# A change to a kernel

A Trainium2 kernel in raw Bass. Each change is traced through the code before it is run; then its result is given, and at the end why.

## The inputs

From the reference program:

~~~python
D_MODEL = 1024
BATCH = 1
SEQ = 256
DEPTH = 1
SSD_INNER = D_MODEL
SSD_HEAD_DIM = 64
SSD_HEADS = SSD_INNER // SSD_HEAD_DIM
SSD_GROUPS = 4
SSD_STATE = 128
SSD_CHUNK = 128
SSD_CONV = 4
SSD_BC = SSD_GROUPS * SSD_STATE
SSD_CONV_CH = SSD_INNER + 2 * SSD_BC
DT_MIN = 0.001
DT_MAX = 0.1
ATT_HEAD_DIM = 64
ATT_HEADS = D_MODEL // 128
ATT_INNER = ATT_HEADS * ATT_HEAD_DIM
Q_BLOCK = 128
N_GROUPS = 4
EXPERTS_PER_GROUP = 4
N_EXPERTS = N_GROUPS * EXPERTS_PER_GROUP
TOP_K = 2
EXPERT_FF = D_MODEL // 2
IN_SIZES = (SSD_INNER, SSD_CONV_CH, SSD_HEADS, ATT_INNER, ATT_INNER, ATT_INNER, ATT_HEADS, D_MODEL, D_MODEL)
N_IN = sum(IN_SIZES)
N_MOD = 6
DEEPNORM_ALPHA = (2 * DEPTH) ** 0.25
DEEPNORM_BETA = (8 * DEPTH) ** -0.25
LN_EPS = 1e-5
DEPTH_2 = 2
HEAD_DIM = 64
ROPE_THETA = 10000.0
NORM_EPS = 1e-6
QUERY_BLOCK = 128
N_MEM = 256
SWA_HEADS = 8
SWA_KV_HEADS = 2
SWA_WINDOW = 128
NSA_HEADS = 8
NSA_KV_GROUPS = 2
NSA_CMP_BLOCK = 32
NSA_CMP_STRIDE = 16
NSA_SEL_BLOCK = 64
def setup_inputs(seed=0):
    out = dict(first_inputs(seed))
    for name, value in second_inputs(seed + 1).items():
        if name != "x":
            out[name + "_2"] = value
    return out
def setup_inputs(seed=0):
    import zlib
    import numpy as np
    out = dict(_drawn_inputs(seed))
    spreads = {}
    factors = {'b_mod': 3.553,
     'conv_b': 5.441,
     'd_skip': 3.688,
     'ssd_norm_w': 4.55,
     'b_router_group': 6.046,
     'b_router_expert': 8.0,
     'swa_sinks_2': 3.651,
     'nsa_pe_k_2': 8.0,
     'mla_q_norm_2': 3.851,
     'norm_xattn_2': 3.464}
    for name, (base, spread) in spreads.items():
        noise = np.random.default_rng([zlib.crc32(name.encode()), seed]).standard_normal(out[name].shape)
        drawn = base * np.exp(spread * noise) if base else spread * noise
        out[name] = jnp.asarray(drawn.astype(out[name].dtype))
    for name, factor in factors.items():
        out[name] = (out[name] * factor).astype(out[name].dtype)
    return out
~~~

## The kernel

This version passes the check below. Parts that the changes do not touch are left out, as marked.

~~~python
# ... lines 1 to 3 stand in the diff
from concourse import mybir
F32 = mybir.dt.float32
F32R = mybir.dt.float32r
I32 = mybir.dt.int32
ALU = mybir.AluOpType
ACT = mybir.ActivationFunctionType
AX_X = mybir.AxisListType.X
P = 128
SEQ = 256
TB = SEQ // P
D = 1024
# ... lines 15 to 19 left out
SSD_HEADS, SSD_P, SSD_GROUPS, SSD_N = 16, 64, 4, 128
SSD_R = SSD_HEADS // SSD_GROUPS
CONV_TILES = (D + 2 * SSD_GROUPS * SSD_N) // P
CONV_K = 4
FOX_HEADS = 8
OFF_Z, OFF_XBC, OFF_DT, OFF_Q, OFF_K, OFF_V, OFF_F, OFF_GS, OFF_GA = (
    int(v) for v in np.cumsum([0, D, CONV_TILES * P, SSD_HEADS, 512, 512, 512, FOX_HEADS, D]))
# ... lines 27 to 36 left out
HEADS, HD = 8, 64
# ... lines 38 to 40 left out
MLA_Q, MLA_KV, MLA_QK, MLA_ROPE = 384, 256, 96, 32
XH, XD = 4, 128
# ... lines 43 to 55 left out
    def __init__(self, ap, full, free, given=0):
        self.ap, self.full, self.free, self.given = ap, full, free, given
        self.start, self.per, self.uses, self.total = {}, {}, {}, given
    def begin(self, part, per_round):
        self.part, self.start[part], self.per[part], self.uses[part] = part, self.total, per_round, {}
# ... lines 61 to 69 left out
    def nth(self, part, name, rnd=0):
        return self.start[part] + rnd * self.per[part] + self.uses[part][rnd if part == "layer" else 0].index(name) + 1
# ... lines 72 to 76 left out
    def done(self, ins):
        ins.then_inc(self.sem, 1)
        self.n += 1
    def settle(self):
        self.eng.wait_ge(self.sem, self.base + self.rnd * self.per + self.n)
# ... lines 82 to 88 left out
        for part, (rounds, names) in parts.items():
# ... lines 90 to 92 left out
    def at(self, part, name, rnd=0):
# ... lines 94 to 97 left out
MOD_CHUNKS = [f"mod{i}" for i in range(6 * D // HALF)]
# ... lines 99 to 121 left out
    done = sum(GATE_PARTS_AT[:n])
# ... lines 123 to 125 left out
FIRST_SPLIT = [f"xbc{i}" for i in range(4)] + ["q", "k", "v", "z0", "z1", "ga0", "ga1"]
# ... lines 127 to 137 left out
def heads_of(step):
    return 2 if step[0] == "x" else 4
# ... lines 140 to 150 left out
    place, at, landed = {}, 0, [0] * SLOTS
    for part, (rounds, names) in PARTS.items():
# ... lines 153 to 169 left out
def two_blocks(nc, t, out):
    with ExitStack() as ctx, nc.allow_non_contiguous_dma(reason="small vectors turned onto partitions"):
# ... lines 172 to 175 left out
        ring_at = -(-nc.sbuf_base // 32) * 32
        ring = sb("ring", [P, SLOTS, SLOT])
        x_rows = sb("x_rows", [P, TB, D])
        h_rows_at = -(-nc.sbuf_base // 32) * 32
        h_rows = sb("h_rows", [P, TB, D])
# ... lines 181 to 186 stand in the diff
        cmp_mask = sb("cmp_mask", [P, TB, CMP])
        head_of = sb("head_of", [P, HEADS])
        half_power = sb("half_power", [P, TB])
# ... lines 190 to 196 left out
        c_col = sb("c_col", [P, KD])
        c_act = sb("c_act", [P, KD])
        conv_col = sb("conv_col", [P, CONV_TILES * (CONV_K + 1) + KD])
# ... lines 200 to 205 stand in the diff
        route_b = sb("route_b", [P, N_GROUPS + N_EXPERTS])
        rt = sb("rt", [P, TB, N_GROUPS + N_EXPERTS])
        rt_s = sb("rt_s", [P, 24, TB, PER_GROUP])
# ... lines 209 to 221 left out
        neg_max = sb("neg_max", [P, 2, HEADS])
        den = sb("den", [P, 4, HEADS])
        rden = sb("rden", [P, 2, HEADS])
        sink_neg = sb("sink_neg", [P, HEADS])
        sink_e = sb("sink_e", [P, 4, HEADS])
        branch_g = sb("branch_g", [P, TB, HEADS * 3])
# ... lines 228 to 231 left out
        cmp_hv = sb("cmp_hv", [HD, 2, HEADS // 2, CMP])
        cmp_k = sb("cmp_k", [P, 2 * CMP])
        strip_head = sb("strip_head", [P, 1])
        arena_at = -(-nc.sbuf_base // 32) * 32
# ... lines 236 to 241 stand in the diff
            assert at + n <= ARENA, (at, shape)
            v = arena[:, at:at + n]
            if len(shape) == 2:
                v = v.rearrange("p (a b) -> p a b", b=shape[1])
            elif len(shape) == 3:
                v = v.rearrange("p (a b c) -> p a b c", b=shape[1], c=shape[2])
            return v
        GATES_AT = 12 * D + CONV_TILES * (SEQ + CONV_K - 1) + TB * D
        at = 0
        mod = view(at, 6, D)
        xs = view(at, TB, SSD_HEADS, SSD_P)
# ... lines 253 to 270 left out
        at += 6 * D
        PAD = SEQ + CONV_K - 1
        BIAS_ROW = P - (len(MOD_CHUNKS) - len(MOD_FIRST)) * (HALF // P)
# ... lines 274 to 279 stand in the diff
        resid = view(at, TB, D)
        at += TB * D
        assert at == GATES_AT
# ... lines 283 to 287 left out
        x_end, cb, states = view(at, SSD_HEADS, SSD_P), view(at + 1024, TB * SSD_GROUPS, P), view(at + 2048, SSD_GROUPS, SSD_R * SSD_P)
# ... lines 289 to 300 left out
        at = 0
# ... lines 302 to 329 left out
        mla_q = view(at, TB, HEADS * MLA_QK)
        at += TB * HEADS * MLA_QK
        mla_k = view(at, TB, HEADS * MLA_QK)
        at += TB * HEADS * MLA_QK
        cmp_v = view(at, HEADS, HD)
        at += HEADS * HD
# ... lines 336 to 340 left out
        at = S_AT + 3072
# ... lines 342 to 348 left out
        def view_r(name, at, *shape):
            return nc.alloc_sbuf_tensor_at(name, [P, *shape], F32R, offset=arena_at + at * 4)
        early_places = view_r("early_w0", QT_AT + SLOT, SLOT), view_r("early_w1", QT_AT, SLOT)
        late_places = view_r("late_w0", 0, SLOT), view_r("late_w1", LAT_AT, SLOT)
        early_small = view_r("early_w2", QT_AT - 2816, SLOT // 2)
        high_w = {name: late_places[(i + 1) % 2] for i, name in enumerate(SPLIT)}
        high_w["gu1"] = view_r("gu_w", 2 * PW + KD * SEQ, SLOT)
        for rnd in range(LAYERS):
            first, second = early_places if rnd == 0 else early_places[::-1]
            third, fourth = (f"in{i}" for i in IN_ORDERS[rnd][3:5])
            high_w.update({(name, rnd): place for name, place in (("in0", first), ("in1", early_small), ("in2", second), (third, first),
                                                                  (fourth, second), ("in5", first), ("g0", second))})
        first_places = view_r("first_w0", S_AT - 2048, SLOT), view_r("first_w1", 0, SLOT)
        high_w.update({name: first_places[i % 2] for i, name in enumerate(FIRST_SPLIT)})
        first_high = view_r("first_high", 6 * D + CONV_TILES * SEQ, KD, SEQ)
        mix_high, mix_low = first_low, h_t_r
        in_proj = nc.alloc_sbuf_tensor_at("gate_w1", [P, TB, PW], F32R, offset=arena_at)
        in_gates = nc.alloc_sbuf_tensor_at("gate_w0", [P, TB, 3 * D], F32R, offset=arena_at + TB * PW * 4)
        gate_high_w = [in_gates[:, :, 5 * HALF:], in_proj[:, :, 0:HALF], in_proj[:, :, C_BQ:C_BQ + HALF], view_r("gate_w3", QT_AT - 2816 + 1024, TB, HALF)[:, :, :]]
        ROT_AT, KT_AT = QT_AT - 2816, QT_AT + 2048
        o_low = {"a": view_r("oa_low", LAT_AT - 1024, KF, SEQ), "b": view_r("ob_low", SLOT, KF, SEQ), "c": view_r("oc_low", ROT_AT, KF, SEQ)}
        o_high = {"a": view_r("oa_high", ROT_AT + 1024, KF, SEQ), "b": view_r("ob_high", KT_AT, KF, SEQ), "c": view_r("oc_high", KT_AT + 1024, KF, SEQ)}
        o_low["x"], o_high["x"] = o_low["a"], o_high["a"]
        mg_high, mem_high, hf_high = (view_r(name, v, KD, SEQ) for name, v in (("mg_high", ROT_AT), ("mem_high", KT_AT + 3072), ("hf_high", QT_AT)))
        hx_high, mem_low, h_low = view_r("hx_high", 2 * PW, KD, SEQ), view_r("mem_low", S_AT, KD, SEQ), h_t_r
        ff_high, ff_low = view_r("ff_high", KT_AT, KFF, SEQ), view_r("ff_low", TB * PW, KFF, SEQ)
# ... lines 375 to 378 left out
        S, PT = bank("s", 2, 2), bank("p", 4, 2)
# ... lines 380 to 413 left out
        sums_exp, forget_ready = sem("sums_exp"), sem("forget_ready")
        seg_exp, seg_cut, decay_ready = sem("seg_exp"), sem("seg_cut"), sem("decay_ready")
        conv_ready, xdt_ready = sem("conv_ready"), sem("xdt_ready")
# ... lines 417 to 448 left out
        def chunk(eng, part, name, rnd=0):
# ... lines 450 to 462 left out
        def _(pe):
            def claim(b, name, rnd=0):
                v = b.turn(name, rnd)
                if not (isinstance(v, int) and v == 0):
                    pe.wait_ge(b.free, v)
# ... lines 468 to 497 left out
            def product_rows(part, name, tag, lhs, w, nk, lo, n, rnd=0, last=True, blocks=range(TB), midway=None):
                for tb in blocks:
# ... lines 500 to 502 left out
                    for k in range(nk):
                        if midway is not None and tb == blocks[0] and k == nk // 2:
                            midway()
                        for i, (x, a) in enumerate(both):
                            ins = pe.matmul(b.ap[:, 0:n], x[:, k, tb * P:(tb + 1) * P], a[:, k, lo:lo + n],
                                            start=k == 0 and i == 0, stop=k == nk - 1 and i == len(both) - 1)
# ... lines 509 to 511 left out
            def product_turned(part, name, tag, rhs, w, nk, rnd=0, midway=None, second_half=None):
                for f in range(4):
# ... lines 514 to 518 left out
                    for k in range(nk):
                        if midway is not None and f == 0 and k == nk // 2:
                            midway()
                        both = passes(w, rhs)
                        for i, (a, x) in enumerate(both):
                            ins = pe.matmul(b.ap[:, (f % 2) * SEQ:(f % 2 + 1) * SEQ], a[:, k, f * P:(f + 1) * P], x[:, k, :],
                                            start=k == 0 and i == 0, stop=k == nk - 1 and i == len(both) - 1)
# ... lines 526 to 531 left out
                    product_rows(part, name, f"{name}{half}", lhs, w, KF, half * HALF, HALF, rnd, last=half == 1)
            def score_step(part, step, q, kk, rnd=0):
                kind, pp, qb = step
# ... lines 535 to 541 stand in the diff
                        ins = pe.matmul(s4[:, i, 0:nk], q[0:n, head, qb * P:(qb + 1) * P], kk[0:n, head, 0:nk], start=True, stop=True)
# ... lines 543 to 555 stand in the diff
                p4 = PT.ap[:, :].rearrange("p (i b n) -> p i b n", i=4, b=2)
                pe.wait_ge(probs.sem, probs.at(part, tag, rnd))
                claim(PT, tag, rnd)
                n = masked.parts[part].index(tag)
                for i in range(heads_of(step)):
# ... lines 561 to 563 left out
            def output_step(part, step, v, rnd=0, width=HD):
# ... lines 565 to 567 left out
                for i in range(heads_of(step)):
# ... lines 569 to 572 left out
            def attention(part, steps, q, kk, v, rnd=0, width=HD, filler=None, inner={}):
                for step in steps[:2]:
                    score_step(part, step, q, kk(step), rnd)
                for n, step in enumerate(steps):
# ... lines 577 to 579 left out
                    if n + 2 < len(steps):
                        score_step(part, steps[n + 2], q, kk(steps[n + 2]), rnd)
# ... lines 582 to 587 left out
            def modulation(i):
                name, b = MOD_CHUNKS[i], mod_bank(i)
                if i in MOD_SUMMED:
                    pe.wait_ge(mod_parts, MOD_SUMMED.index(i) + 1)
                    claim(b, name)
                    pe.matmul(b.ap[:, 0:HALF], tri[:, P:SEQ], mod_cols(i), start=True, stop=False)
                    used["first", name] = (mod_parts, lambda rnd: MOD_SUMMED.index(i) + 1)
                else:
                    w = keys(chunk(pe, "first", name), KD, HALF)
                    claim(b, name)
                    for k in range(KD):
                        pe.matmul(b.ap[:, 0:HALF], c_act[:, k:k + 1].broadcast_to([P, P]), w[:, k, :], start=k == 0, stop=False)
                    used["first", name] = (b, name)
                modulation_end(i)
            def modulation_end(i):
                b = mod_bank(i)
                for j in range(HALF // P):
                    row = BIAS_ROW + (i - len(MOD_FIRST)) * (HALF // P) + j
                    ins = pe.matmul(b.ap[:, j * P:(j + 1) * P], ident[BIAS_ROW:, row:row + 1].broadcast_to([P - BIAS_ROW, P]), stage[BIAS_ROW:, :],
                                    start=False, stop=j == HALF // P - 1)
                ins.then_inc(b.full, 1)
            def mod_strips(i):
# ... lines 610 to 612 left out
                if biased:
                    pe.wait_ge(in_small, 16)
                    pe.matmul(b.ap[0:32, 0:HALF], tri[0:1, P:P + 32], b_mod[0:1, 0, i * HALF:(i + 1) * HALF], start=True, stop=False)
                w = keys(chunk(pe, "first", name), KD, HALF)
                for k in range(KD):
                    lanes = slice(32 * (k % 4), 32 * (k % 4) + 32)
                    ins = pe.matmul(b.ap[lanes, 0:HALF], c_act[:, k:k + 1].broadcast_to([P, 32]), w[:, k, :],
# ... lines 620 to 622 left out
            def strips_sum(i):
# ... lines 624 to 627 left out
                ins = pe.matmul(b.ap[:, 0:HALF], strip_head[:, 0:1].broadcast_to([P, P]), mod_cols(i), start=True, stop=summed)
# ... lines 629 to 654 left out
                pe.wait_ge(rows.sem, rows.at("first", ("h_left", "h_right")[half]))
# ... lines 656 to 676 left out
                for tb in range(TB):
                    ins = pe.matmul(PT.ap[:, tb * HALF:tb * HALF + 24], dt_lanes[:, tb * P:(tb + 1) * P], group_sel, start=True, stop=True)
                ins.then_inc(PT.full, 1)
# ... lines 680 to 685 stand in the diff
            w = keys(high_of("xbc0", 0), KD, HALF), keys(ring_r[:, PLACE["first", "xbc0"][0], :], KD, HALF)
# ... lines 687 to 692 stand in the diff
                    product_turned("first", name, name, x, w, KD)
            modulation(8)
            def gate_half(name, tb):
# ... lines 696 to 702 stand in the diff
            turn_rows("fox", [lambda tb, k=k: fox_o[:, tb, k * P:(k + 1) * P] for k in range(KF)])
            turned("first", "fox", 2)
            product_wide("first", "att", fox_ot)
            claim(X, "sums")
            a_in = dt_a[:, 1, :, :].rearrange("p t h -> p (t h)")
            pe.matmul(X.ap[:, 0:32], tri[:, 0:P], a_in, start=True, stop=True)
            pe.matmul(X.ap[:, 32:64], tri[:, P:SEQ], a_in, start=True, stop=True).then_inc(X.full, 1)
            pe.wait_ge(conv_ready, 4)
# ... lines 711 to 714 left out
            for r in range(4):
                tb, half = divmod(r, 2)
# ... lines 717 to 727 left out
            for c in range(TB):
                for g in range(SSD_GROUPS):
                    b = G[g % 2]
                    claim(b, f"seg{c}{g}")
                    for r in range(SSD_R):
                        h = g * SSD_R + r
                        ins = pe.matmul(b.ap[:, r * P:(r + 1) * P], dt_a[:, 1, c, h:h + 1].broadcast_to([P, P]), tri[:, 0:P],
# ... lines 735 to 765 left out
                pe.wait_ge(rows.sem, rows.at("first", f"gy{tb}"))
                turn_block("gy", tb, lambda k: ssd_y[:, tb, k * P:(k + 1) * P])
            def mg_block(tb):
                pe.wait_ge(rows.sem, rows.at("first", f"mg{tb}"))
# ... lines 770 to 792 left out
                pe.wait_ge(rows.sem, rows.at("first", f"h2_{tb}"))
# ... lines 794 to 806 left out
            pe.matmul(X.ap[:, 48:48 + SLOT_TOKENS], ones, tri[:, 0:SLOT_TOKENS], start=True, stop=True).then_inc(X.full, 1)
# ... lines 808 to 904 left out
            for l in range(LAYERS):
# ... lines 906 to 939 left out
                n = HEADS * MLA_QK
                w = chunk(pe, "layer", "qb", l)[:, 0:3 * n].rearrange("p (k n) -> p k n", n=n)
                product_rows("layer", "qb", "qb0", lat_t, w, 3, 0, HALF, l, last=False)
                product_rows("layer", "qb", "qb1", lat_t, w, 3, HALF, n - HALF, l)
# ... lines 944 to 946 left out
                def pair(src, lo, i):
                    return lambda tb: src[:, tb, lo + i * P:lo + (i + 1) * P]
                pe.wait_ge(rows.sem, rows.at("layer", "twice", l))
                turn_rows("nsc", [pair(kc_twice, 0, i) for i in range(4)], l)
                pe.wait_ge(rows.sem, rows.at("layer", "swa", l))
                turn_rows("swa", [pair(swa_r, 0, i) for i in range(4)] + [lambda tb: swa_r[:, tb, 512:640]], l)
                turned("layer", "swa", 3, l)
# ... lines 954 to 966 left out
                    used["layer", name] = (G1, name)
                def mixer_scores(n):
                    step = MIXER_STEPS[n]
# ... lines 970 to 977 stand in the diff
                    elif kind in ("sel", "win"):
                        at_k = 2 + (kind == "win")
                        score_step("layer", step, qt[:, 4:8, :], kt[:, at_k:at_k + 1, :], l)
# ... lines 981 to 990 left out
                def mixer_output(n):
# ... lines 992 to 997 left out
                    elif step[0] == "mla":
                        output_step("layer", step, lambda s, i, b: mla_v[:, b, (4 * s[1] + i) * HD:(4 * s[1] + i + 1) * HD], l)
                    else:
                        at_v = {"swa": C_AV, "sel": C_VS, "win": C_VW}[step[0]]
# ... lines 1002 to 1004 left out
                turn_rows("nsr", [pair(proj, C_BQ, i) for i in range(4)], l)
                turn_rows("nsq", [pair(nsa_q, 0, i) for i in range(4)]
                          + [lambda tb: nsa_k[:, tb, 0:P], lambda tb: nsa_k[:, tb, P:2 * P]], l)
                mixer_scores(1)
                for n in range(len(MIXER_STEPS)):
# ... lines 1010 to 1015 left out
                    if n + 2 == FIRST_MLA:
                        pe.wait_ge(rows.sem, rows.at("layer", "mla_v", l))
                        turn_rows("mq", [lambda tb, h=h: mla_q[:, tb, h * MLA_QK:(h + 1) * MLA_QK] for h in range(HEADS)], l, MLA_QK)
                        turn_rows("mk", [lambda tb, h=h: mla_k[:, tb, h * MLA_QK:(h + 1) * MLA_QK] for h in range(HEADS)], l, MLA_QK)
# ... lines 1020 to 1156 left out
        def _(sync):
            last = [None] * SLOTS
            def sources(part, name, rnd):
# ... lines 1160 to 1184 left out
                w, lo, n = {"qb": ("mla_w_q_b_2", 0, HEADS * MLA_QK), "kvb": ("mla_w_kv_b_2", 0, D), "bra": ("w_br_a_2", 0, D),
# ... lines 1186 to 1300 left out
                pool.wait_ge(var_ready.sem, var_ready.at("first", name))
# ... lines 1302 to 1310 left out
        def _(act):
            st = Steps(act, act_steps)
            act.wait_ge(in_c, 16)
            act.activation(c_act[:, :], c_col[:, :], ACT.Tanh, scale=0.5).then_inc(c_tanh, 1)
# ... lines 1315 to 1320 left out
            for dst, src in ((bias24[:, 0:SSD_HEADS], "dt_bias"), (bias24[:, SSD_HEADS:], "forget_b"), (a_log_b[:, :], "a_log"),
                             (d_skip_b[:, :], "d_skip"), (route_b[:, 0:N_GROUPS], "b_router_group"), (route_b[:, N_GROUPS:], "b_router_expert")):
                act.dma_start(dst, t[src].broadcast_to([P, dst.shape[1]])).then_inc(in_vec, 16)
# ... lines 1324 to 1330 left out
            def take(part, name, dst, func=ACT.Copy, scale=1.0, rnd=0, only=range(2)):
                for i in only:
# ... lines 1333 to 1340 left out
                    act.activation(d, src, func, scale=scale if isinstance(scale, float) else scale[:, i:i + 1]).then_inc(b.free, 1)
# ... lines 1342 to 1362 left out
            def exp_step(part, step, rnd=0):
                tag, nk = step_tag(step), keys_of(step)
# ... lines 1365 to 1411 left out
            act.activation(sp[:, 1], sp[:, 1], ACT.Exp, scale=-1.0).then_inc(sp_exp, 1)
            act.wait_ge(sp_one, 1)
            act.activation(sp[:, 3], sp[:, 2], ACT.Ln).then_inc(sp_ln, 1)
# ... lines 1415 to 1426 left out
            for i in range(2):
                for tb, b in enumerate(G):
                    act.wait_ge(b.full, b.nth("first", f"z{i}"))
                    act.activation(z_silu[:, tb, i * HALF:(i + 1) * HALF], b.ap[:, :], ACT.Tanh, scale=0.5).then_inc(z_tanhed, 1)
# ... lines 1431 to 1435 left out
            def take_gate_half(name, tb):
                b, i = G[tb], int(name[2:])
                act.wait_ge(b.full, b.nth("first", name))
                act.activation(gate_ssd[:, tb, i * HALF:(i + 1) * HALF], b.ap[:, :], ACT.Tanh, scale=0.5).then_inc(b.free, 1)
# ... lines 1440 to 1444 left out
            act.wait_ge(X.free, X.nth("first", "sums"))
# ... lines 1446 to 1466 left out
            for i, name in enumerate(["ln1_g", "ln1_b", "ln2_g", "ln2_b"]):
                act.dma_start(ln_rows[:, i, :], t[name].broadcast_to([P, D])).then_inc(in_ln, 16)
# ... lines 1469 to 1481 left out
            def layer_vectors(l):
                for lo, name, n in ((G_MIX, "norm_mix_2", KD), (G_XATTN, "norm_xattn_2", KD), (G_MEM, "norm_mem_2", KD), (G_FFN, "norm_ffn_2", KD),
                                    (G_QN, "mla_q_norm_2", 3), (G_KVN, "mla_kv_norm_2", 2)):
                    act.dma_start(stage[lo:lo + n, :], t[name][l].rearrange("(t p) -> t p", p=P)).then_inc(in_layer, 16)
                for lo, name in ((G_PEK, "nsa_pe_k_2"), (G_PEV, "nsa_pe_v_2")):
                    act.dma_start(stage[lo:lo + 16, :], t[name][l].rearrange("(j a) d -> j (a d)", a=2)).then_inc(in_layer, 16)
                act.dma_start(sink_neg[:, :], t["swa_sinks_2"][l].rearrange("(a n) -> a n", a=1).broadcast_to([P, HEADS])).then_inc(in_layer, 16)
# ... lines 1489 to 1498 left out
            with act.Fori(0, n_pairs) as q:
                act.wait_ge(M0.full, M0.nth("moe", "gate", q))
                act.activation(expert_t[:, 0, :], M0.ap[:, :], ACT.Tanh, scale=0.5).then_inc(expert_tanhed, 1)
# ... lines 1502 to 1504 left out
            for l in range(LAYERS):
                def done(tag):
                    b = banks_of("layer", tag)[1]
                    return b.full, b.nth("layer", tag, l)
# ... lines 1509 to 1530 left out
                def take_in(i):
                    if i in PAIRED:
                        take("layer", f"in{i}", lambda tb: proj[:, tb, IN_AT[i]:IN_AT[i + 1]].rearrange("p (r f d) -> p f r d", f=2, d=HD),
                             scale=mix_scale[:, 0, :], rnd=l)
# ... lines 1535 to 1547 left out
                act.activation(branch_g[:, :, :], proj[:, :, C_BG:C_QA], ACT.Tanh, scale=0.5).then_inc(bg_tanhed, 1)
# ... lines 1549 to 1573 left out
                act.wait_ge(rows.sem, rows.at("layer", "swa", l))
# ... lines 1575 to 1584 left out
                def mixer_exp(n):
# ... lines 1586 to 1590 left out
                    act.activation(scores[:, n % 2, 0, 0:P], scores[:, n % 2, 0, 0:P], ACT.Exp, scale=-1.0).then_inc(probs.sem, 1)
                mixer_exp(0)
                for n, step in enumerate(MIXER_STEPS):
# ... lines 1594 to 1605 left out
                    if n == AT_CMPH:
                        act.wait_ge(X.full, X.nth("layer", "cmph", l))
                        act.activation(cmp_h[:, 0:2].rearrange("p v g n -> p (v g n)"), X.ap[0:HD, 0:4 * CMP], ACT.Tanh, scale=0.5).then_inc(cmp_tanhed, 1)
# ... lines 1609 to 1653 left out
                if l + 1 == LAYERS:
                    act.dma_start(x_gain[:, :], t["norm_final_2"].rearrange("(a n) -> a n", a=1).broadcast_to([P, D])).then_inc(in_ln, 16)
# ... lines 1656 to 1661 left out
                for c in range(KFF // 2):
                    act.wait_ge(G0.free, G0.nth("layer", f"gu{c}", l))
                    act.activation(ff_tmp[:, c % 2, :], ff_tmp[:, 4 + c % 2, :], ACT.Tanh, scale=0.5).then_inc(gate_tanhed, 1)
# ... lines 1665 to 1679 left out
        def _(dve):
# ... lines 1681 to 1683 left out
            def across(v, n):
                return v.unsqueeze(1).broadcast_to([v.shape[0], n, v.shape[1]])
# ... lines 1686 to 1691 left out
            def turned_low(tag, tiles, dst, high, rnd, gains=None, start=0):
                for k in range(start, tiles):
# ... lines 1694 to 1696 left out
                    if gains is not None:
                        ins = dve.scalar_tensor_tensor(dst[:, k, :], b.ap[:, i * SEQ:(i + 1) * SEQ], gains[:, k:k + 1],
                                                       high[:, k, :].bitcast(F32), ALU.mult, ALU.subtract)
                    elif i == 1:
                        ins = dve.tensor_tensor(dst[:, k - 1:k + 1, :], b.ap[:, :].rearrange("p (k n) -> p k n", n=SEQ),
                                                high[:, k - 1:k + 1, :].bitcast(F32), ALU.subtract)
                    if i == 1:
                        ins.then_inc(b.free, 1)
            def make_low(name, part="layer", rnd=0):
                n, slot = chunk_size(name), PLACE[part, name][0]
                dve.wait_ge(high_ready.sem, high_ready.at(part, *in_round(name, rnd)))
                dve.tensor_tensor(ring_r[:, slot, 0:n], ring[:, slot, 0:n], high_of(name, rnd)[:, 0:n].bitcast(F32), ALU.subtract).then_inc(low_ready.sem, 1)
# ... lines 1709 to 1724 left out
            def layer_norm_end(part, name, src, dst):
                dve.wait_ge(rstd_ready.sem, rstd_ready.at(part, name))
                for tb in range(TB):
                    st.done(dve.tensor_scalar(dst[:, tb, :], src[:, tb, :], mean_var[:, tb, 0:1], rstd[:, tb:tb + 1], ALU.subtract, ALU.mult))
                st.settle()
            def scale_shift(v, scale, shift):
                st.done(dve.tensor_tensor(v, v, across(scale, TB), ALU.mult))
                st.settle()
                return dve.tensor_tensor(v, v, across(shift, TB), ALU.add)
            def mask_step(part, step, rnd=0):
                kind, pp, qb = step
                tag, nk = step_tag(step), keys_of(step)
                n = masked.parts[part].index(tag)
                scale = {"mla": MLA_QK, "x": XD}.get(kind, HD) ** -0.5
                nh = heads_of(step)
                s4 = S.ap[:, :].rearrange("p (i n) -> p i n", n=SEQ)[:, 0:nh, 0:nk]
                dst = scores[:, n % 2, 0:nh, 0:nk]
                low = neg_max[:, n % 2, 0:nh]
                dve.wait_ge(S.full, S.nth(part, tag, rnd))
# ... lines 1744 to 1751 stand in the diff
                if kind == "swa":
                    st.done(ins)
                    st.settle()
                    sink = sink_neg[:, :].rearrange("p (f a r) -> p f a r", f=2, a=2)[:, :, pp, :]
# ... lines 1756 to 1758 left out
                    ins = dve.tensor_tensor(sink_e[:, n % 4, 0:4].rearrange("p (f r) -> p f r", f=2), low4, sink, ALU.subtract)
                ins.then_inc(masked.sem, 1)
            def finish_step(part, step, dst, rnd=0, gate=None, width=HD, first=False):
                tag = step_tag(step)
                n = masked.parts[part].index(tag)
                nh = heads_of(step)
                total, inv = den[:, n % 4, 0:nh], rden[:, n % 2, 0:nh]
                dve.wait_ge(probs.sem, probs.at(part, tag, rnd))
                if step[0] == "swa":
# ... lines 1768 to 1771 left out
                if gate is not None:
                    inv4 = inv.rearrange("p (f r) -> p f r", f=2)
                    st.done(dve.tensor_tensor(inv4, inv4, gate, ALU.mult))
# ... lines 1775 to 1777 left out
                if gate is None or first:
# ... lines 1779 to 1788 left out
            def attention(part, steps, dst, rnd=0, gate=None, width=HD, end=None, between={}):
# ... lines 1790 to 1793 left out
                for n, step in enumerate(steps):
                    if n + 2 < len(steps):
                        mask_step(part, steps[n + 2], rnd)
                    ins = finish_step(part, step, dst(step), rnd, gate(step) if gate else None, width)
# ... lines 1798 to 1847 left out
            for half, name in enumerate(("h_left", "h_right")):
                v = h_rows[:, :, half * HALF:(half + 1) * HALF]
                scale, shift = MOD_CHUNKS[2 + half], MOD_CHUNKS[half]
                b, b_shift = mod_bank(2 + half), mod_bank(half)
                dve.wait_ge(b.full, b.nth("first", scale))
                dve.scalar_tensor_tensor(v, across(b.ap[:, 0:HALF], TB), 1.0, v, ALU.add, ALU.mult).then_inc(b.free, 1)
                dve.wait_ge(b.free, b.nth("first", scale))
                dve.wait_ge(b_shift.full, b_shift.nth("first", shift))
                dve.tensor_tensor(v, v, across(b_shift.ap[:, 0:HALF], TB), ALU.add).then_inc(rows.sem, 1)
                dve.wait_ge(rows.sem, rows.at("first", name))
# ... lines 1858 to 1860 left out
            for half, name in enumerate(("xbc0a", "xbc0")):
# ... lines 1862 to 1864 left out
                dve.tensor_tensor(first_low[:, tiles, :], h_t[:, tiles, :], first_high[:, tiles, :].bitcast(F32), ALU.subtract).then_inc(first_low_ready, 1)
                slot, part = PLACE["first", "xbc0"][0], slice(half * SLOT // 2, (half + 1) * SLOT // 2)
                dve.wait_ge(high_ready.sem, high_ready.at("first", name))
                dve.tensor_tensor(ring_r[:, slot, part], ring[:, slot, part], high_of("xbc0", 0)[:, part].bitcast(F32), ALU.subtract).then_inc(low_ready.sem, 1)
# ... lines 1869 to 1878 left out
            st.done(dve.tensor_tensor(sp[:, 0, 0, :], PT.ap[:, 0:24], bias24[:, :], ALU.add))
            dve.tensor_tensor(sp[:, 0, 1, :], PT.ap[:, HALF:HALF + 24], bias24[:, :], ALU.add).then_inc(PT.free, 1)
            st.settle()
            dve.wait_ge(PT.free, PT.nth("first", "dtf"))
            st.done(dve.tensor_scalar(sp[:, 0, :, SSD_HEADS:], sp[:, 0, :, SSD_HEADS:], -1.0, None, ALU.mult))
            st.settle()
            dve.scalar_tensor_tensor(sp[:, 1], sp[:, 0], -1.0, sp[:, 0], ALU.mult, ALU.max).then_inc(sp_abs, 1)
            dve.wait_ge(sp_exp, 1)
            dve.tensor_scalar(sp[:, 2], sp[:, 1], 1.0, None, ALU.add).then_inc(sp_one, 1)
            dve.wait_ge(sp_one, 1)
            st.done(dve.tensor_scalar(sp[:, 4], sp[:, 2], -1.0, None, ALU.add))
            st.settle()
            st.done(dve.tensor_scalar(sp[:, 5], sp[:, 4], 0.0, None, ALU.is_equal))
            st.settle()
            st.done(dve.tensor_tensor(sp[:, 4], sp[:, 4], sp[:, 5], ALU.add))
            st.settle()
            st.done(dve.reciprocal(sp[:, 4], sp[:, 4]))
            st.done(dve.tensor_tensor(sp[:, 5], sp[:, 5], sp[:, 1], ALU.mult))
            st.settle()
            st.done(dve.tensor_tensor(sp[:, 4], sp[:, 4], sp[:, 1], ALU.mult))
            st.settle()
            dve.wait_ge(sp_ln, 1)
            st.done(dve.tensor_tensor(sp[:, 3], sp[:, 3], sp[:, 4], ALU.mult))
            st.settle()
            st.done(dve.tensor_tensor(sp[:, 3], sp[:, 3], sp[:, 5], ALU.add))
            st.settle()
# ... lines 1905 to 1911 stand in the diff
                for b in G:
                    dve.wait_ge(b.free, b.nth("first", f"xbc{c}"))
                for j in range(CONV_K):
# ... lines 1915 to 1927 left out
            def conv_gate(c):
                dve.wait_ge(conv_tanhed, c + 1)
                u = conv[:, 4 * c:4 * c + 4, :]
                dve.scalar_tensor_tensor(u, conv_tanh[:, 4 * c:4 * c + 4, :], 1.0, u, ALU.add, ALU.mult).then_inc(conv_ready, 1)
# ... lines 1932 to 1940 left out
            make_low("z0", "first")
            conv_gate(0)
            conv_gate(1)
            make_low("z1", "first")
            conv_gate(2)
            conv_gate(3)
            for i in range(2):
                for tb, b in enumerate(G):
                    z = z_silu[:, tb, i * HALF:(i + 1) * HALF]
# ... lines 1950 to 1955 stand in the diff
            for tb in range(TB):
                st.done(dve.tensor_scalar(angle[:, 2, tb, :], inv_freq[:, :], pos_f[:, tb:tb + 1], None, ALU.mult))
            st.settle()
# ... lines 1959 to 1993 left out
            dve.wait_ge(X.full, X.nth("first", "sums"))
            st.done(dve.tensor_copy(dt_a[:, 2], X.ap[:, 0:32].rearrange("p (t h) -> p t h", t=TB)))
            st.settle()
            dve.tensor_tensor(dt_a[:, 4], X.ap[:, 32:64].rearrange("p (t h) -> p t h", t=TB), dt_a[:, 2], ALU.subtract).then_inc(X.free, 1)
            for r in range(4):
                tb, half = divmod(r, 2)
# ... lines 2000 to 2011 left out
            for i in range(TB * SSD_GROUPS):
                c, g = divmod(i, SSD_GROUPS)
                b = G[g % 2]
                dve.wait_ge(b.full, b.nth("first", f"seg{c}{g}"))
                dve.tensor_tensor(decay[:, i], b.ap[:, :].rearrange("p (r n) -> p r n", n=P),
                                  over(dt_a[:, 2, c, g * SSD_R:(g + 1) * SSD_R], P), ALU.subtract).then_inc(b.free, 1)
# ... lines 2018 to 2020 left out
            for i in range(TB * SSD_GROUPS):
                dve.wait_ge(seg_exp, i + 1)
                dve.tensor_tensor(decay[:, i], decay[:, i], across(cb[:, i, :], SSD_R), ALU.mult).then_inc(decay_ready, 1)
# ... lines 2024 to 2028 left out
                dve.wait_ge(squares.sem, squares.at("first", f"gy{tb}"))
                dve.tensor_scalar(var_in[:, one_tb], square_sum[:, one_tb], 1.0 / D, LN_EPS, ALU.mult, ALU.add).then_inc(var_ready.sem, 1)
                dve.wait_ge(rstd_ready.sem, rstd_ready.at("first", f"gy{tb}"))
# ... lines 2032 to 2092 left out
                dve.wait_ge(rstd_ready.sem, rstd_ready.at("first", f"ln1_{tb}"))
# ... lines 2094 to 2102 left out
                dve.wait_ge(rstd_ready.sem, rstd_ready.at("first", f"h2_{tb}"))
# ... lines 2104 to 2153 left out
            dve.tensor_tensor(small(0), rt[:, :, 0:N_GROUPS], over(one(2), N_GROUPS), ALU.subtract).then_inc(route_in, 1)
# ... lines 2155 to 2164 left out
            dve.tensor_tensor(one(12), one(11), one(10), ALU.subtract).then_inc(route_in, 1)
# ... lines 2166 to 2222 left out
            with dve.Fori(0, n_pairs) as q:
# ... lines 2224 to 2227 left out
                dve.wait_ge(M0.free, M0.nth("moe", "gate", q))
# ... lines 2229 to 2242 left out
            for tb, b in enumerate((S, PT)):
                dve.wait_ge(b.full, b.nth("mid", "sums"))
# ... lines 2245 to 2273 left out
            for b in (S, PT):
                dve.wait_ge(b.free, b.nth("mid", "sums"))
# ... lines 2276 to 2280 left out
            for l in range(LAYERS):
# ... lines 2282 to 2319 left out
                dve.wait_ge(rows.sem, rows.at("layer", "swa", l))
# ... lines 2321 to 2327 left out
                for half, name in enumerate(("g0a", "g0")):
                    slot, part = PLACE["layer", "g0"][0], slice(half * SLOT // 2, (half + 1) * SLOT // 2)
                    dve.wait_ge(high_ready.sem, high_ready.at("layer", name, l))
                    dve.tensor_tensor(ring_r[:, slot, part], ring[:, slot, part], high_of("g0", l)[:, part].bitcast(F32), ALU.subtract).then_inc(low_ready.sem, 1)
# ... lines 2332 to 2369 left out
                def gate_blocks():
# ... lines 2371 to 2374 left out
                    dve.tensor_copy(cmp_hv[:, :, :, :], cmp_h[:, 3].unsqueeze(2).broadcast_to([HD, 2, HEADS // 2, CMP])).then_inc(rows.sem, 1)
                def take_blocks():
                    dve.wait_ge(X.full, X.nth("layer", "cmpkv", l))
                    st.done(dve.tensor_copy(cmp_k[:, :], X.ap[:, 0:2 * CMP]))
                    dve.tensor_tensor(cmp_v[:, :, :], across(X.ap[:, 64:64 + HD], HEADS), over(head_of[:, :], HD), ALU.mult).then_inc(X.free, 1)
                def block_scores(n):
                    return scores[:, n % 2, 0, 0:P].rearrange("p (h n) -> p h n", n=CMP)
                def mask_blocks(n, step):
                    tag, qb, s8 = step_tag(step), step[2], block_scores(n)
# ... lines 2384 to 2396 left out
                    dve.tensor_tensor(s8, s8, over(neg_max[:, n % 2, :], CMP), ALU.subtract).then_inc(masked.sem, 1)
# ... lines 2398 to 2440 left out
                def make_gate_low(name, q):
                    dve.wait_ge(gate_high, gate_number(name, q, l))
                    dve.tensor_tensor(gate_piece(name, q, ring_r), gate_piece(name, q, ring), gate_high_w[q].bitcast(F32), ALU.subtract).then_inc(gate_low, 1)
# ... lines 2444 to 2524 left out
                def hidden_low(c):
                    v = ff_t[:, 2 * c:2 * c + 2, :]
                    dve.wait_ge(ff_high_ready, l * (KFF // 2) + c + 1)
                    dve.tensor_tensor(ff_low[:, 2 * c:2 * c + 2, :], v, ff_high[:, 2 * c:2 * c + 2, :].bitcast(F32), ALU.subtract).then_inc(ff_low_ready, 1)
                for c in range(KFF // 2):
# ... lines 2530 to 2532 left out
                    dve.tensor_tensor(ff_tmp[:, 4 + c % 2, :].rearrange("p (k n) -> p k n", n=SEQ), G0.ap[:, :].rearrange("p (k n) -> p k n", n=SEQ),
                                      across(root_row[:, 0, :], 2), ALU.mult).then_inc(G0.free, 1)
# ... lines 2535 to 2612 left out
~~~

## The check

Each version is built for the chip and then run in the instruction-level simulator with its race detector on. The run must end, and the outputs must be finite and agree with the reference within bounds. A version can fail by a data race, a semaphore race, a deadlock, NaN or inf, wrong values, a read of memory that it has not written, or a refusal by the build. The simulator fills memory that was never written with NaN and refuses most reads of bytes that still belong to an earlier tile.

## Change 1, to the kernel above

~~~diff
--- before.py
+++ after.py
@@ -1,3 +1,4 @@
+import itertools
 from contextlib import ExitStack
 import numpy as np
 import concourse.bass as bass
@@ -181,6 +182,7 @@
         h_t_at = -(-nc.sbuf_base // 32) * 32
         h_t = sb("h_t", [P, KD, SEQ])
         ident = sb("ident", [P, P])
+        tri_at = -(-nc.sbuf_base // 32) * 32
         tri = sb("tri", [P, SEQ])
         causal = sb("causal", [P, SEQ])
         windowed = sb("windowed", [P, SEQ])
@@ -200,6 +202,7 @@
         bias24 = sb("bias24", [P, SSD_HEADS + FOX_HEADS])
         a_log_b = sb("a_log_b", [P, SSD_HEADS])
         d_skip_b = sb("d_skip_b", [P, SSD_HEADS])
+        sp_at = -(-nc.sbuf_base // 32) * 32
         sp = sb("sp", [P, 6, TB, SSD_HEADS + FOX_HEADS])
         dt_a = sb("dt_a", [P, 5, TB, SSD_HEADS])
         route_w = sb("route_w", [P, KD, N_GROUPS + N_EXPERTS])
@@ -236,6 +239,8 @@
         arena = sb("arena", [P, ARENA])
         ring_r = nc.alloc_sbuf_tensor_at("ring_r", [P, SLOTS, SLOT], F32R, offset=ring_at)
         first_low = nc.alloc_sbuf_tensor_at("first_low", [P, KD, SEQ], F32R, offset=h_rows_at)
+        tri_r = nc.alloc_sbuf_tensor_at("tri_r", [P, SEQ], F32R, offset=tri_at)
+        forget_r = nc.alloc_sbuf_tensor_at("forget_r", [P, 6, TB, SSD_HEADS + FOX_HEADS], F32R, offset=sp_at)[:, :, :, SSD_HEADS:]
         h_t_r = nc.alloc_sbuf_tensor_at("h_t_r", [P, KD, SEQ], F32R, offset=h_t_at)
         def view(at, *shape):
             n = int(np.prod(shape))
@@ -274,6 +279,8 @@
         xbc_pad = view(at, CONV_TILES, PAD)
         conv_tanh = view(at, CONV_TILES, SEQ)
         decay = view(at, TB * SSD_GROUPS, SSD_R, P)
+        fox_mask = view(at, 2 * FOX_HEADS // 2, SEQ)
+        fox_mask0 = view(at + FOX_HEADS * SEQ, FOX_HEADS, P)
         ln_rows = view(at, 4, D)
         at += CONV_TILES * PAD
         z_silu = view(at, TB, D)
@@ -535,7 +542,7 @@
                 nk = keys_of(step)
                 claim(S, step_tag(step), rnd)
                 s4 = S.ap[:, :].rearrange("p (i n) -> p i n", n=SEQ)
-                for i in range(heads_of(step)):
+                for i in range(heads_of(step)) if kind in ("mla", "x") else (0, 2, 1, 3):
                     half, pr = divmod(i, 2)
                     if kind in ("mla", "x"):
                         head, lo, n = heads_of(step) * pp + i, 0, MLA_QK if kind == "mla" else XD
@@ -543,13 +550,7 @@
                         continue
                     lo, pair = HD * half, 2 * pp + pr
                     kpair = pair if kind == "fox" else 0
-                    ins = pe.matmul(s4[:, i, 0:nk], q[lo:lo + HD, pair, qb * P:(qb + 1) * P], kk[lo:lo + HD, kpair, 0:nk],
-                                    start=True, stop=kind != "fox")
-                    if kind == "fox":
-                        forget = lambda b: sp[:, 5, b, SSD_HEADS + 2 * pair + half:SSD_HEADS + 2 * pair + half + 1].broadcast_to([P, P])
-                        ins = pe.matmul(s4[:, i, 0:nk], forget(0), tri[:, 0:nk], start=False, stop=qb == 0)
-                        if qb == 1:
-                            ins = pe.matmul(s4[:, i, P:SEQ], forget(1), tri[:, 0:P], start=False, stop=True)
+                    ins = pe.matmul(s4[:, i, 0:nk], q[lo:lo + HD, pair, qb * P:(qb + 1) * P], kk[lo:lo + HD, kpair, 0:nk], start=True, stop=True)
                 ins.then_inc(S.full, 1)
             def turn_probs(part, step, rnd=0):
                 tag, kbs = step_tag(step), keys_of(step) // P
@@ -680,6 +681,18 @@
             def right_half():
                 pe.wait_ge(first_low_ready, 2)
                 pe.wait_ge(low_ready.sem, low_ready.at("first", "xbc0"))
+            def forget_sums():
+                pe.wait_ge(forget_ready, 1)
+                for pp, b in enumerate((S, PT)):
+                    claim(b, "forget")
+                    for i in range(4):
+                        head = 4 * pp + 2 * (i % 2) + i // 2
+                        gate = lambda part, tb: forget_r[:, part, tb, head:head + 1].broadcast_to([P, P])
+                        for part in range(2):
+                            pe.matmul(b.ap[:, i * SEQ:(i + 1) * SEQ], gate(part, 0), tri_r[:, :], start=part == 0, stop=False)
+                        for part in range(2):
+                            ins = pe.matmul(b.ap[:, i * SEQ + P:(i + 1) * SEQ], gate(part, 1), tri_r[:, 0:P], start=False, stop=part == 1)
+                    ins.then_inc(b.full, 1)
             x = first_high, first_low
             pe.wait_ge(first_low_ready, 1)
             pe.wait_ge(low_ready.sem, low_ready.at("first", "xbc0a"))
@@ -687,6 +700,8 @@
             product_turned("first", "xbc0", "xbc0", x, w, KD, midway=right_half, second_half=lanes_sum)
             for name in FIRST_SPLIT[1:]:
                 w = weights("first", name, KD, HALF)
+                if name == "ga1":
+                    forget_sums()
                 if name in ("v", "z0", "z1", "ga0", "ga1"):
                     product_rows("first", name, name, x, w, KD, 0, HALF)
                 else:
@@ -696,7 +711,6 @@
                 product_rows("first", name, name, h_t, keys(chunk(pe, "first", name), KD, HALF), KD, 0, HALF, last=tb == 1, blocks=(tb,))
             for b in G:
                 pe.wait_ge(b.free, b.nth("first", "v"))
-            pe.wait_ge(forget_ready, 1)
             attention("first", FOX_STEPS, q_t, lambda s: k_t, lambda s, i, b: v_rows[
                 :, b, (2 * (2 * s[1] + i % 2) + i // 2) * HD:(2 * (2 * s[1] + i % 2) + i // 2 + 1) * HD], filler=lambda half: gate_half(*half), inner={2: 9, 3: 10})
             pe.wait_ge(O.free, O.nth("first", step_tag(FOX_STEPS[-1])))
@@ -970,8 +984,7 @@
                     kind, pp, qb = step
                     if kind == "cmp":
                         claim(S, step_tag(step), l)
-                        for h in range(HEADS):
-                            f, pr = divmod(h, 4)
+                        for pr, f in itertools.product(range(4), range(2)):
                             ins = pe.matmul(S.ap[:, f * HALF + pr * CMP:f * HALF + (pr + 1) * CMP], kt[f * HD:(f + 1) * HD, 4 + pr, qb * P:(qb + 1) * P],
                                             cmp_k[f * HD:(f + 1) * HD, f * CMP:(f + 1) * CMP], start=True, stop=True)
                         ins.then_inc(S.full, 1)
@@ -1744,8 +1757,11 @@
                 if kind == "x":
                     ins = dve.tensor_scalar(dst, s4, -scale, None, ALU.mult)
                 else:
-                    m = causal[:, P:SEQ] if qb == 0 else windowed[:, :] if kind == "swa" else causal[:, :]
-                    ins = dve.scalar_tensor_tensor(dst, s4, -scale, across(m, 4), ALU.mult, ALU.add)
+                    if kind == "fox":
+                        m = (fox_mask0 if qb == 0 else fox_mask)[:, 4 * pp:4 * pp + 4, :]
+                    else:
+                        m = across(causal[:, P:SEQ] if qb == 0 else windowed[:, :] if kind == "swa" else causal[:, :], 4)
+                    ins = dve.scalar_tensor_tensor(dst, s4, -scale, m, ALU.mult, ALU.add)
                 ins.then_inc(S.free, 1)
                 dve.wait_ge(S.free, S.nth(part, tag, rnd))
                 ins = dve.tensor_reduce(low, dst, AX_X, ALU.min)
@@ -1905,7 +1921,9 @@
             st.done(dve.scalar_tensor_tensor(sp[:, 5], sp[:, 0], 0.0, sp[:, 3], ALU.max, ALU.add))
             st.settle()
             st.done(dve.tensor_copy(dt_a[:, 0], sp[:, 5, :, 0:SSD_HEADS]))
-            st.done(dve.tensor_scalar(sp[:, 5, :, SSD_HEADS:], sp[:, 5, :, SSD_HEADS:], HD ** 0.5, None, ALU.mult))
+            st.done(dve.tensor_copy(forget_r[:, 0], sp[:, 5, :, SSD_HEADS:]))
+            st.settle()
+            st.done(dve.tensor_tensor(forget_r[:, 1], sp[:, 5, :, SSD_HEADS:], forget_r[:, 0].bitcast(F32), ALU.subtract))
             st.settle()
             dve.scalar_tensor_tensor(dt_a[:, 1], dt_a[:, 0], -1.0, across(a_log_b[:, :], TB), ALU.mult, ALU.mult).then_inc(forget_ready, 1)
             def convolve(c):
@@ -1950,6 +1968,14 @@
                     dve.wait_ge(z_tanhed, 2 * i + tb + 1)
                     dve.scalar_tensor_tensor(z, z, 1.0, b.ap[:, :], ALU.add, ALU.mult).then_inc(b.free, 1)
                 make_low(f"ga{i}", "first")
+            for pp, b in enumerate((S, PT)):
+                sums = b.ap[:, :].rearrange("p (i n) -> p i n", n=SEQ)
+                dve.wait_ge(b.full, b.nth("first", "forget"))
+                st.done(dve.scalar_tensor_tensor(fox_mask0[:, 4 * pp:4 * pp + 4, :], sums[:, :, 0:P], -1.0, across(causal[:, P:SEQ], 4), ALU.mult, ALU.add))
+                dve.scalar_tensor_tensor(fox_mask[:, 4 * pp:4 * pp + 4, :], sums, -1.0, across(causal[:, :], 4), ALU.mult, ALU.add).then_inc(b.free, 1)
+            for b in (S, PT):
+                dve.wait_ge(b.free, b.nth("first", "forget"))
+            st.settle()
             dve.wait_ge(consts, 1)
             st.done(dve.tensor_copy(pos_f[:, :], pos_i[:, :]))
             st.settle()
~~~

### Trace

1. The hunks, in order.
- `import itertools`; `tri_at` and `sp_at` record addresses.
- `tri_r` (F32R over `tri`) and `forget_r` (F32R over `sp`, columns 16:24).
- `fox_mask` [8, 256] at `at`, `fox_mask0` [8, 128] at `at + 2048`, over `xbc_pad`, `conv_tanh`, `decay`, `ln_rows`.
- `score_step`: head order (0, 2, 1, 3); the forget matmuls into S are removed.
- New `forget_sums`: waits on `forget_ready`, claims S and PT as "forget", 16 matmuls each, increments `b.full`; called at "ga1".
- The old `pe.wait_ge(forget_ready, 1)` is removed.
- "cmp" scores: order (pr, f).
- `mask_step`: fox reads the new masks.
- VectorE: high and low parts into `forget_r[:, 0]` and `forget_r[:, 1]`; the factor `HD ** 0.5` is removed.
- VectorE: masks built from S and PT, `b.free` incremented.

2. Arithmetic. Before: dst = -scale·(qk + 8·f sums) + causal, scale = 64^-0.5 = 1/8, so -qk/8 - sums + causal. After: mask = -sums + causal, the same. Slot i held head 2·pair + half = 4pp + 2·(i % 2) + i // 2, which equals the new `head`. For qb = 0, `sums[:, :, 0:P]` holds only block 0 times `tri[:, 0:P]`, since block 1 goes to columns `i*SEQ + P` upward. For qb = 1 both blocks, as before. The values agree.

3. Accumulation in `forget_sums`. S is `bank("s", 2, 2)`, two banks, four slots of 256 columns: i = 0, 1 in the first bank, i = 2, 3 in the second. Group i = 0 starts, adds three times and stops before i = 1 starts. The start of i = 1 clears bits over the bank, but the Trainium skill (PSUM — Partial Sum Buffer) states that this clears bits and not data, and group 0 is complete. All these matmuls contract over 128 rows, so one row tile. PT has the same shape. No group is interleaved.

4. Reordered scores. `lo = HD * half`: i = 0, 1 use rows 0:64, i = 2, 3 rows 64:128. Order 0, 2, 1, 3 alternates row tile and bank together: rows 0:64 always land in the first bank, rows 64:128 in the second. For "cmp", f = 0 writes columns 0 + pr·CMP, f = 1 writes `HALF` + pr·CMP; with HALF = 512 each row tile keeps one bank. The single `S.full` increment on the last matmul is sound because matmuls complete in program order, so this closes.

5. Semaphore counts for "forget". `nth` looks the name up in `self.uses[part]`. On TensorE, `claim(b, "forget")` presumably registers it (lines 61 to 69 are left out). TensorE's body is defined first, so VectorE's `nth("first", "forget")` finds the name. Each claim has one `full` and one `free` increment. On PT "dtf" comes before "forget", then the fox tags; S has "forget" before the first fox tag. The counts balance.

6. Deadlock? TensorE at "ga1": `weights("first", "ga1")` comes before `forget_sums()` and needs at most `make_low("ga1")`, which VectorE runs at the end of the z loop, ahead of the new block. `forget_ready` fires much earlier. PT's claim needs the "dtf" free, incremented before that. VectorE then waits on `full` for "forget", which TensorE reaches. No cycle forms.

7. Writes into `sp[:, 0]` and `sp[:, 1]`, columns 16:24. Earlier readers of `sp[:, 0]` are VectorE instructions, the last being `scalar_tensor_tensor(sp[:, 5], sp[:, 0], ...)`, followed by `st.settle()`. `sp[:, 1]` was read and written by ScalarE's Exp, ordered by `dve.wait_ge(sp_exp, 1)`; its later VectorE readers settle. High part, settle, low part, settle, then the `forget_ready` increment. TensorE waits on it before the first read. Ordered.

8. Writes into `fox_mask` and `fox_mask0`, elements 0 to 3072 from `at`. PAD = 259. `xbc_pad` tiles 0 to 11 overlap; they are read by `convolve` on VectorE, and their ScalarE writers are covered by `dve.wait_ge(b.free, ... f"xbc{c}")`. `conv_tanh` tiles 0 to 11 overlap (12 × 256 = 3072), which is `conv_gate(0)`, `(1)`, `(2)`. ScalarE's writes are covered by `conv_tanhed`. The reads in `conv_gate` increment `conv_ready` and are not settled; is the same-engine write after read ordered? VectorE never waits on `conv_ready` in the printed lines. Between lie waits on `z_tanhed`, `high_ready` and `b.full` "forget". TensorE waits on `conv_ready` only after attention. The chain through `low_ready` exists: `make_low("ga1")` follows all four `conv_gate` calls on VectorE, TensorE waits for it in `weights`, then increments `full`. That chain carries the earlier instructions only if completion on VectorE is in order; its queue is strict FIFO. The lines of `weights` are left out. The hazard is remote but not closed by a direct wait.

9. Later reuse of those bytes. `decay` is written after `X.full` "sums", which TensorE increments after the fox attention, itself dependent on every `mask_step`. `ln_rows` loads come later on ScalarE, after the same wait chain. The masks are read in `mask_step` after `st.settle()` and the `free` waits. Closed.

10. Float32r operands. `forget_r` is written by VectorE under its F32R name, by `tensor_copy` and `tensor_tensor`, as `ring_r`, `first_low` and `h_t_r` are written for their float32r matmuls. `first_high` and `high_w` are likewise F32R tensors with their own producers. `tri_r` is different: no hunk writes it. Its bytes are written only under the F32 name `tri`, in the left-out setup, and the diff does not touch that setup. So the new matmuls read, as moving operand `tri_r[:, :]`, a float32r tensor whose producer emits plain float32 under another name. The Trainium skill (DMA: Bandwidth & Descriptors) states that a float32r destination always casts, so float32r is a format a producer converts into, not a mere view. Every other printed float32r operand has a writer with float32r output; this one has none. Two outcomes follow: the build for the chip rejects a float32r matmul input that no instruction rounded to float32r, or the simulator sees `tri_r` as a tensor never written under its name. The Trainium skill does not say which. If memory is followed by address alone, the values 0 and 1 are exact and the result is right.

11. Broadcast stationary operand. `gate(...)` is a step-0 broadcast of one F32R column with 128 columns and outputs of 256 or 128 columns from partition 0. Offsets are whole 4-byte elements, so alignment holds. The Trainium skill does not say whether float32r allows a step-0 stationary pattern; this is a second exposure to refusal.

12. Weighing. Arithmetic, banks, counts and ordering hold, with the `conv_tanh` overwrite a small race risk. The open defect is `tri_r`, consumed as float32r with no writer under that name or type. The build comes before the simulation, so a refusal would be met first and on every schedule; an unwritten-read report ranks second, a pass third. The forecast is refusal by the build.

Verdict before the run: the build refuses it (chance of passing: 36 in 100).

### Result

The version read memory that it had not written, or went out of bounds.

~~~text
RuntimeError: Attempt to read data for sbuf tensor tri_r_51 (id: 65) accessed memory that's potentially conflicting with
  - tri (line 174, 
~~~

## Trying a fix

Step 10 found it: `tri_r_51` (id 65) is the unwritten alias, and `tri` (line 174, where the message is cut) holds the bytes. The repair tried here supplies a float32r copy at its own bytes, since plain `tri` is still read, and makes TensorE wait for it.

~~~diff
--- before.py
+++ after.py
@@ -183,5 +183,4 @@
         h_t = sb("h_t", [P, KD, SEQ])
         ident = sb("ident", [P, P])
-        tri_at = -(-nc.sbuf_base // 32) * 32
         tri = sb("tri", [P, SEQ])
         causal = sb("causal", [P, SEQ])
@@ -240,5 +239,4 @@
         ring_r = nc.alloc_sbuf_tensor_at("ring_r", [P, SLOTS, SLOT], F32R, offset=ring_at)
         first_low = nc.alloc_sbuf_tensor_at("first_low", [P, KD, SEQ], F32R, offset=h_rows_at)
-        tri_r = nc.alloc_sbuf_tensor_at("tri_r", [P, SEQ], F32R, offset=tri_at)
         forget_r = nc.alloc_sbuf_tensor_at("forget_r", [P, 6, TB, SSD_HEADS + FOX_HEADS], F32R, offset=sp_at)[:, :, :, SSD_HEADS:]
         h_t_r = nc.alloc_sbuf_tensor_at("h_t_r", [P, KD, SEQ], F32R, offset=h_t_at)
@@ -282,4 +280,5 @@
         fox_mask = view(at, 2 * FOX_HEADS // 2, SEQ)
         fox_mask0 = view(at + FOX_HEADS * SEQ, FOX_HEADS, P)
+        tri_r = nc.alloc_sbuf_tensor_at("tri_r", [P, SEQ], F32R, offset=arena_at + (at + 3 * FOX_HEADS * P) * 4)
         ln_rows = view(at, 4, D)
         at += CONV_TILES * PAD
@@ -683,5 +682,5 @@
                 pe.wait_ge(low_ready.sem, low_ready.at("first", "xbc0"))
             def forget_sums():
-                pe.wait_ge(forget_ready, 1)
+                pe.wait_ge(forget_ready, 2)
                 for pp, b in enumerate((S, PT)):
                     claim(b, "forget")
@@ -1963,4 +1962,6 @@
             conv_gate(2)
             conv_gate(3)
+            dve.wait_ge(conv_ready, 4)
+            dve.tensor_copy(tri_r[:, :], tri[:, :]).then_inc(forget_ready, 1)
             for i in range(2):
                 for tb, b in enumerate(G):
@@ -1969,4 +1970,5 @@
                     dve.scalar_tensor_tensor(z, z, 1.0, b.ap[:, :], ALU.add, ALU.mult).then_inc(b.free, 1)
                 make_low(f"ga{i}", "first")
+            dve.wait_ge(consts, 1)
             for pp, b in enumerate((S, PT)):
                 sums = b.ap[:, :].rearrange("p (i n) -> p i n", n=SEQ)
~~~

The copy writes `tri_r` in columns 3072 to 3327 behind the fox masks, after `conv_ready` reaches 4, and the second `forget_ready` count orders TensorE's reads. `decay` reuses the bytes only after the attention. No space is added. The earlier `consts` wait covers the masks' `causal` reads. Left-out users of that arena stretch, a refusal of the broadcast float32r column, or a race hidden so far remain the risks, so passing is likely but not certain. Chance of passing: 70 in 100.

The patched version passed the check.

The run confirms that a float32r copy with its own writer and bytes cures the fault (the patched version was not run on a chip). The rest of the change stays, with one more VectorE copy and a wait by TensorE for its increment. That `dve.wait_ge(consts, 1)` covers the `causal` reads is a guess at left-out lines. The new copy reads `tri` ahead of that wait, so what orders this read after the writes of `tri` also stands in left-out lines. No run tested the `conv_ready` wait alone. The printed lines show no other place to mend.

## Why change 1 failed

The rule comes from the message and the check's description: most reads under one tensor's name are refused while the bytes still belong to another. The build accepted the kernel.

Before the change TensorE read these bytes as `tri`, in `forget(0), tri[:, 0:nk]`, so the name read was the name written. Two printed aliases of the passing kernel are written under their own names: `make_low` writes `ring_r[:, slot, 0:n]`, and VectorE writes `first_low[:, tiles, :]`.

On a chip the aliased bytes would hold the intended `tri` values, so harm is unclear (not run).

The trace in hindsight. Step 10 found the cause: "`tri_r` is different: no hunk writes it". Step 12 ranked it wrongly: "a refusal would be met first and on every schedule; an unwritten-read report ranks second". The refusal rested on an assumed builder rule, drawn from the DMA statement that a float32r destination always casts, which concerns DMAs only. The check's description stated that the simulator refuses most reads of bytes that still belong to an earlier tile, and `offset=tri_at` with no writer fits that. Step 11's "second exposure to refusal" did not come true: the patched version keeps the broadcast operand.

Step 8 counted rightly: 3072 / 256 = 12, so the masks cover `conv_tanh` tiles 0 to 11, and it rightly noted that no direct wait orders those writes after the reads in `conv_gate`. The patched version keeps those writes and adds `dve.wait_ge(conv_ready, 4)` ahead of them; whether they race without it is not shown by its run.

To carry over. When a change adds an `alloc_sbuf_tensor_at` alias over an existing tensor, look for a write under the alias's own name to the bytes that it reads, after their last write under the other name and before that read. Where there is none, expect the simulator's refusal of the read, and do not rank an unstated builder rule above it.
